# A change to a kernel

A Trainium2 kernel in raw Bass. Each change is traced through the code before it is run; then its result is given, and at the end why.

## The inputs

From the reference program:

~~~python
D_MODEL = 1024
BATCH = 1
SEQ = 256
DEPTH = 2
CTX_LEN = 256
GRID_W = 64
MIX_WIDTH = D_MODEL
A_WIDTH = MIX_WIDTH // 2
A_GROUPS = 4
A_GROUP_CH = A_WIDTH // A_GROUPS
A_CHUNK = 128
NA_HEADS = 8
NA_HEAD_DIM = (MIX_WIDTH - A_WIDTH) // NA_HEADS
NA_WIDTH = NA_HEADS * NA_HEAD_DIM
NA_WIN_ROWS = 8
NA_WIN_COLS = 16
O_NA_Q = 2 * A_WIDTH
O_NA_K = O_NA_Q + NA_WIDTH
O_NA_V = O_NA_K + NA_WIDTH
AB_IN_WIDTH = O_NA_V + NA_WIDTH
FN_WIDTH = MIX_WIDTH // 2
FN_GROUPS = 4
FN_GROUP_CH = FN_WIDTH // FN_GROUPS
GLA_HEADS = 4
GLA_VAL_WIDTH = MIX_WIDTH - FN_WIDTH
GLA_KEY_WIDTH = GLA_VAL_WIDTH // 2
GLA_DK = GLA_KEY_WIDTH // GLA_HEADS
GLA_DV = GLA_VAL_WIDTH // GLA_HEADS
GLA_LOW_RANK = 16
GLA_GATE_TEMP = 16.0
GLA_CHUNK = 64
O_Q = FN_WIDTH
O_K = O_Q + GLA_KEY_WIDTH
O_V = O_K + GLA_KEY_WIDTH
O_G = O_V + GLA_VAL_WIDTH
O_A = O_G + GLA_VAL_WIDTH
CD_IN_WIDTH = O_A + 2 * GLA_LOW_RANK
FFN_HIDDEN = -(-8 * D_MODEL // (3 * 256)) * 256
ROPE_BASE = 10000.0
RMS_EPS = 1e-6
def setup_inputs(seed=0):
    out = dict(first_inputs(seed))
    for name, value in second_inputs(seed + 1).items():
        if name != "x":
            out[name + "_2"] = value
    return out
def setup_inputs(seed=0):
    import zlib
    import numpy as np
    out = dict(_drawn_inputs(seed))
    spreads = {}
    factors = {'ab_sgu_norm_w': 4.17,
     'ab_sgu_b': 4.471,
     'ab_rel_bias': 4.228,
     'cd_decay_b_fwd': 5.575,
     'cd_decay_b_bwd': 6.329,
     'cd_head_norm_w': 4.107,
     'ev_ckv_gain_2': 6.802,
     'ev_sinks_2': 52.553,
     'od_pe_k_2': 37.632,
     'od_pe_v_2': 4.453}
    for name, (base, spread) in spreads.items():
        noise = np.random.default_rng([zlib.crc32(name.encode()), seed]).standard_normal(out[name].shape)
        drawn = base * np.exp(spread * noise) if base else spread * noise
        out[name] = jnp.asarray(drawn.astype(out[name].dtype))
    for name, factor in factors.items():
        out[name] = (out[name] * factor).astype(out[name].dtype)
    return out
~~~

## The kernel

This version passes the check below. Parts that the changes do not touch are left out, as marked.

~~~python
from contextlib import ExitStack
import math
import numpy as np
import concourse.bass as bass
from concourse import mybir
F32 = mybir.dt.float32
U32 = mybir.dt.uint32
F32R = mybir.dt.float32r
ALU = mybir.AluOpType
ACT = mybir.ActivationFunctionType
AX_X = mybir.AxisListType.X
P = 128
D = 1024
DC = D // P
SEQ = 256
CTX = 256
TT = SEQ + CTX
# ... lines 18 to 21 left out
NEG = -1e30
# ... lines 23 to 25 left out
TILES = 16
SLOT = TILES * P
RING = 6
# ... lines 29 to 44 left out
N_SMALL = _at
N_EARLY = COL["final_norm_w"][0]
ARENA = 25440
PASSES = 2
# ... lines 49 to 60 stand in the diff
FFN_AT = [SLOTS_ADA + 10 + 4]
FFN_AT.append(FFN_AT[0] + SLOTS_FFN + 8 + 4 + 4)
FFN_AT.append(FFN_AT[1] + SLOTS_FFN + 8 + 4 + 4 + 4)
HIGH_AHEAD, LOW_AHEAD = 3, 2
N_SLOTS = SLOTS_ADA + 10 + 4 + SLOTS_FFN + 8 + 4 + SLOTS_FFN + 8 + 4 + 8 + SLOTS_FFN + 7 + 4 + 4 + 8 + SLOTS_MOE
class Tally:
    def __init__(self):
        self.count, self.per, self.i = {}, {}, None
    def up(self, name, n=1):
        self.count[name] = self.count.get(name, 0) + n
        v = self.count[name]
        return v + self.i * self.per[name] if self.i is not None and name in self.per else v
    def enter(self, i, per):
        self.i, self.per, self.before = i, per, dict(self.count)
# ... lines 75 to 80 left out
def build(nc, stream, ada_stream, c_rows, small, x_t, ctx_t, mem_t, ab_bias, sgu, t5_bias, band_bias, cmp_bias, out):
    with ExitStack() as ctx:
        def sb(name, cols, dt=F32):
            return ctx.enter_context(nc.sbuf_tensor(name, [P, cols], dt))
        sems = {}
        def sem(name):
            if name not in sems:
                sems[name] = ctx.enter_context(nc.semaphore(name))
            return sems[name]
        with ExitStack() as plain:
            ring, hs, arena = (plain.enter_context(nc.sbuf_tensor(name, [P, cols], F32)) for name, cols in (
# ... lines 92 to 94 left out
        ring_part, hs_part = sb("ring_part", RING * SLOT, F32R), sb("h_part", DC * TT, F32R)
        arena_part = sb("arena_part", ARENA, F32R)
        xs = sb("x_stream", DC * TT)
        consts = sb("consts", N_SMALL)
        mod = sb("mod", 2 * 48 * 2)
        mod_scale = sb("mod_scale", 2 * 2 * DC * 2)
        silu_c = sb("silu_c", 2 * DC)
        rstd = sb("rstd", TT)
# ... lines 103 to 105 left out
        PS = [ctx.enter_context(nc.psum_tensor(f"bank{i}", [P, 512], F32)) for i in range(BANKS)]
        xv = xs[:, :].rearrange("p (c t) -> p c t", c=DC)
        hv = hs[:, :].rearrange("p (c t) -> p c t", c=DC)
        h_part = hs_part[:, :].rearrange("p (c t) -> p c t", c=DC)
        modv = mod[:, :].rearrange("p (l n s) -> p l n s", l=2, n=48)
# ... lines 111 to 116 left out
        def area(at, cols, pattern=None, **dims):
            assert at + cols <= ARENA, (at, cols)
            v = arena[:, at:at + cols]
            return v.rearrange(pattern, **dims) if pattern else v
        def part_area(at, cols, pattern=None, **dims):
            v = arena_part[:, at:at + cols]
            return v.rearrange(pattern, **dims) if pattern else v
        def shift(l, m, c, s):
            return modv[:, l, 24 * m + c, s:s + 1]
        def gain(l, m, c, s):
            return modv[:, l, 24 * m + 16 + c, s:s + 1]
        T5, BAND, CMPB = ARENA - 6656, ARENA - 2560, ARENA - 512
# ... lines 129 to 132 left out
        AT = T5 - 3 * STEP - 2048 - 1024 - 144
        pt_buf = [area(AT + 3 * STEP + 512 * i, 512) for i in range(4)]
        pt_cmp = [[area(AT + 3 * STEP + 2048 + 512 * t + 256 * u, 256) for u in range(2)] for t in range(2)]
        att_stats = area(AT + 3 * STEP + 3072, 144, "p (i k n) -> p i k n", i=3, k=3)
# ... lines 137 to 145 stand in the diff
        qT = area(4096, 2048, "p (c t) -> p c t", c=4)
# ... lines 147 to 156 stand in the diff
        act_high = part_area(6144, 2048, "p (f t) -> p f t", f=FB)
        down_acc = area(8192, 4096, "p (c t) -> p c t", c=DC)
        silu_buf = [area(12288 + 512 * i, 512) for i in range(2)]
        slot_high = [part_area(13312 + SLOT * i, SLOT) for i in range(2)]
        GA = 0
        def ga(cols, pattern=None, **dims):
# ... lines 163 to 252 left out
        def full(b):
            return sem(f"bank_full{b}")
        def free(b):
            return sem(f"bank_free{b}")
# ... lines 257 to 270 left out
            def next_bank(self):
                b = self.round % BANKS
                self.round += 1
                return self.fill(b)
# ... lines 275 to 291 left out
            def emptied(self):
                return self._nth(self.turn - 1)
            def filled(self):
                return self._nth(self.turn - 1) + 1
            def freed(self, turn):
                return free(self._turn(turn)[0]), self._nth(turn) + 1
# ... lines 298 to 347 left out
        def products(book, w, n_out, rhs, cols, kc=DC, ready=None):
# ... lines 349 to 361 left out
                            m.then_inc(sem("slots_used"), 1)
# ... lines 363 to 371 left out
                        m.then_inc(sem("slots_used"), 1)
                m.then_inc(full(b), 1)
        def token_products(book, w, lhs, tiles, n=2, cols=512):
            parts = w.slots(n)
            per = SLOT // cols
            for t in range(tiles):
                b = book.next_bank()
                book.eng.wait_ge(free(b), book.emptied())
                for k in range(DC):
                    s, j = k // per, k % per
                    m = nc.tensor.matmul(PS[b][:, 0:cols], lhs(k, t), parts[s][:, j * cols:(j + 1) * cols],
                                         start=k == 0, stop=k == DC - 1)
                    if j == 0 and ((s == 0 and t == 0) or (s > 0 and t == tiles - 1)):
                        m.then_inc(sem("slots_used"), 1)
                m.then_inc(full(b), 1)
        def sum_pe(book, name, at, cols, chunks=DC):
            b = book.next_bank()
            book.eng.wait_ge(free(b), book.emptied())
            for c in range(chunks):
                if name:
                    book.eng.wait_ge(sem(name), book.up(name))
                m = nc.tensor.matmul(PS[b][:, 0:cols], ones, at(c), start=c == 0, stop=c == chunks - 1)
            m.then_inc(full(b), 1)
        def root_act(book, cols, eps_at, n=D, to=None):
# ... lines 396 to 398 left out
            nc.scalar.activation(to, PS[b][:, 0:cols], ACT.Sqrt, bias=small_at("eps")[:, eps_at:eps_at + 1],
                                 scale=1.0 / n).then_inc(free(b), 1)
        def root_dve(book, cols, to=None):
            to = rstd[:, 0:cols] if to is None else to
            book.turn += 1
# ... lines 404 to 413 stand in the diff
            for c in range(DC):
                for s in range(sides):
                    t = slice(SEQ * s, SEQ * (s + 1))
                    book.eng.wait_ge(sem("scaled"), book.up("scaled"))
                    nc.scalar.activation(hv[:, c, t], hv[:, c, t], ACT.Identity, bias=shift(l, m, c, s))\
                        .then_inc(sem("h_ready"), 1)
        def rms_dve(book, l, m, sides, rooted=False):
            if not rooted:
                root_dve(book, SEQ * sides)
            for c in range(DC):
                for s in range(sides):
                    t = slice(SEQ * s, SEQ * (s + 1))
                    nc.vector.scalar_tensor_tensor(hv[:, c, t], xv[:, c, t], scalev[:, l, m, c, s:s + 1],
                                                   rstd[:, t], ALU.mult, ALU.mult).then_inc(sem("scaled"), 1)
        def residual_dve(book, l, m, sides, between=None):
            for c in range(DC):
                b = book.next_bank()
                book.eng.wait_ge(full(b), book.filled())
                for s in range(sides):
                    t = slice(SEQ * s, SEQ * (s + 1))
                    last = nc.vector.scalar_tensor_tensor(xv[:, c, t], PS[b][:, t], gain(l, m, c, s), xv[:, c, t],
                                                          ALU.mult, ALU.add)
                last.then_inc(free(b), 1)
                if between:
                    between(c)
# ... lines 439 to 447 left out
        def ln_act(book, n):
# ... lines 449 to 453 left out
                nc.scalar.activation(sqv[:, c, X2], xv[:, c, X2], ACT.Square).then_inc(sem("squared"), 1)
            root_act(book, SEQ, 1)
            for c in range(DC):
                book.eng.wait_ge(sem("scaled"), book.up("scaled"))
                nc.scalar.activation(xv[:, c, X2], xv[:, c, X2], ACT.Identity,
                                     bias=small_at("ln_b")[:, n * DC + c:n * DC + c + 1]).then_inc(sem("ln_ready"), 1)
        def ln_residual_dve(book, between=None):
# ... lines 461 to 467 left out
        def round_dve(book, high, value):
            nc.vector.tensor_copy(high, value).then_inc(sem("rounded"), 1)
            book.eng.wait_ge(sem("rounded"), book.up("rounded"))
        def low_dve(low, value, high):
            return nc.vector.tensor_tensor(low, value, high.bitcast(F32), ALU.subtract)
        def split_slot(book, n, i, used=None, per=RING):
            if used is not None:
                book.eng.wait_ge(sem("slots_used"), used if i is None else used + i * per)
            landed = 16 * (n // RING + 1)
            book.eng.wait_ge(sem(f"slot_landed{n % RING}"), landed if i is None else landed + i * (16 * per // RING))
# ... lines 478 to 494 stand in the diff
                    if c < DC:
                        nc.vector.scalar_tensor_tensor(hv[:, c, t], xv[:, c, t], scalev[:, l, m, c, s:s + 1],
                                                       rstd[:, t], ALU.mult, ALU.mult).then_inc(sem("scaled"), 1)
                for s in range(sides):
                    t = slice(SEQ * s, SEQ * (s + 1))
                    if c:
# ... lines 501 to 507 stand in the diff
            b = book.next_bank()
            book.eng.wait_ge(full(b), book.filled())
            nc.scalar.activation(mean[:, :], PS[b][:, X2], ACT.Identity, scale=1.0 / D).then_inc(free(b), 1)
            for c in range(DC):
                book.eng.wait_ge(sem("centred"), book.up("centred"))
                nc.scalar.activation(sqv[:, c, X2], xv[:, c, X2], ACT.Square).then_inc(sem("squared"), 1)
            root_act(book, SEQ, 1)
            biases = [small_at("ln_b")[:, n * DC + c:n * DC + c + 1] for c in range(DC)]
            for c in range(DC):
                book.eng.wait_ge(sem("scaled"), book.up("scaled"))
                nc.scalar.activation(in_high[:, c, X2], xv[:, c, X2], ACT.Identity, bias=biases[c])                    .then_inc(sem("in_high"), 1)
            for c in range(DC):
                book.eng.wait_ge(sem("in_split"), book.up("in_split"))
                nc.scalar.activation(xv[:, c, X2], xv[:, c, X2], ACT.Identity, bias=biases[c])                    .then_inc(sem("ln_ready"), 1)
        def ln_dve(book, n, split=False):
            book.turn += 1
            book.eng.wait_ge(*book.freed(book.turn - 1))
            for c in range(DC):
                nc.vector.tensor_tensor(xv[:, c, X2], xv[:, c, X2], mean[:, :], ALU.subtract)                    .then_inc(sem("centred"), 1)
            book.up("centred", DC)
            root_dve(book, SEQ)
            for c in range(DC + split):
                if c < DC:
                    nc.vector.scalar_tensor_tensor(xv[:, c, X2], xv[:, c, X2],
                                                   small_at("ln_g")[:, n * DC + c:n * DC + c + 1], rstd[:, X2],
                                                   ALU.mult, ALU.mult).then_inc(sem("scaled"), 1)
                if c and split:
                    book.eng.wait_ge(sem("in_high"), book.up("in_high"))
# ... lines 536 to 554 stand in the diff
                for _ in range(2):
                    pair.append(book.next_bank())
                    book.eng.wait_ge(free(pair[-1]), book.emptied())
                for k in range(DC):
                    book.eng.wait_ge(sem("in_split"), book.up("in_split"))
# ... lines 560 to 590 left out
        def ffn_block_dve(book, cols, nf, n, i, ahead, between=None):
# ... lines 592 to 619 left out
        def ffn_pe(book, w, low, cols):
# ... lines 621 to 628 left out
            ffn_block_pe(book, w, low, cols, FFN_REST)
        def ffn_act(book, cols):
            with nc.scalar.Fori(0, FFN_LOOPS) as i:
                book.enter(i, 16, {})
# ... lines 633 to 647 stand in the diff
            with nc.vector.Fori(0, FFN_LOOPS) as i:
                book.enter(i, 16, {"rounded": FB + SLOTS_BLOCK})
                ffn_block_dve(book, cols, FB, FFN_AT[j], i, SLOTS_BLOCK + 2, in_loop)
# ... lines 651 to 668 left out
        def score_at(n, cols, skip=0):
# ... lines 670 to 678 left out
        def attention_pe(book, steps):
            turned, outs = {}, []
# ... lines 681 to 836 left out
        def step(a, units, n, seg, scale, outs, extra=0, gate=None, mask=None, sink=None, joint=False, keep=None,
                 halves=True, copy_dve=False):
# ... lines 839 to 992 left out
        def _(pe):
# ... lines 994 to 998 left out
            def h_ready(sides):
                def ready(k):
                    pe.wait_ge(sem("h_ready"), bk.up("h_ready", sides))
                return ready
# ... lines 1003 to 1005 left out
            def out_products(mixed, sides, outs, kc=DC):
                for taken in outs:
                    pe.wait_ge(*bk.freed(taken))
                products(bk, w, DC, lambda k: mixed(k), SEQ * sides, kc)
# ... lines 1010 to 1018 left out
                        m.then_inc(sem("slots_used"), 1)
# ... lines 1020 to 1023 left out
            for c in range(DC):
                pe.wait_ge(sem("squared"), bk.up("squared"))
# ... lines 1026 to 1032 left out
            for n in range(TILES):
                columns, rows = PS[b][:, 2 * n:2 * n + 2], ada_row[0:2, n * P:(n + 1) * P]
                if n == 0:
                    nc.tensor.matmul(columns, rows, ident[0:2, 0:2], start=True, stop=True)
# ... lines 1037 to 1046 stand in the diff
                b = bk.next_bank()
                pe.wait_ge(free(b), bk.emptied())
                for t in range(4):
                    m = nc.tensor.matmul(PS[b][:, t * P:(t + 1) * P], v_tok[:, t, g * P:(g + 1) * P], sgu_w[:, g, :],
                                         start=True, stop=True)
# ... lines 1052 to 1061 stand in the diff
            marks["cd_normed"] = bk.count["h_ready"]
            products(bk, w, 2, h_x, SEQ)
            products(bk, w, 2, h_all, TT)
            products(bk, w, 4, h_x, SEQ)
# ... lines 1066 to 1068 left out
            low = small_at("w_lowrank", "p (c n) -> p c n", c=DC)
# ... lines 1070 to 1266 left out
                        m.then_inc(sem("slots_used"), 1)
# ... lines 1268 to 1357 left out
                            m.then_inc(sem("slots_used"), 1)
# ... lines 1359 to 1388 left out
                                m.then_inc(sem("slots_used"), 1)
# ... lines 1390 to 1423 left out
        def _(act):
            bk = Book(act)
            def to(dst, func=ACT.Copy, rows=slice(0, P), cols=TT, scale=1.0):
                b = bk.next_bank()
                act.wait_ge(full(b), bk.filled())
                nc.scalar.activation(dst, PS[b][rows, 0:cols], func, scale=scale).then_inc(free(b), 1)
            act.wait_ge(sem("small_landed"), 16)
            nc.scalar.activation(silu_c[:, :], small_at("c2"), ACT.Silu).then_inc(sem("silu_c_ready"), 1)
            act.wait_ge(sem("x_landed"), 32)
            squares_act(bk, TT, lambda c: None)
            root_act(bk, TT, 0)
            b = bk.next_bank()
            act.wait_ge(full(b), bk.filled())
            for j in range(4):
# ... lines 1438 to 1461 stand in the diff
                act.wait_ge(sem("act_step"), bk.up("act_step"))
            nc.scalar.activation(stats[:, 20:24], stats[:, 16:20], ACT.Sqrt, bias=small_at("eps")[:, 0:1],
# ... lines 1464 to 1478 stand in the diff
            for g in range(4):
# ... lines 1480 to 1565 left out
            def cross(n):
# ... lines 1567 to 1569 left out
                bk.turn += DC
                if n == 1:
                    ln_act_split(bk, n)
                else:
                    ln_act(bk, n)
            bk.up("in_split", 2 * DC)
            cross(1)
            ffn_act(bk, SEQ)
            ln_act(bk, 2)
            for c in range(8):
# ... lines 1580 to 1598 left out
            def split_high(n, i=None):
# ... lines 1600 to 1602 left out
                where, high = moe_slot(n)
# ... lines 1604 to 1660 left out
        def _(dve):
            bk = Book(dve)
            def to(dst, rows=slice(0, P), cols=TT):
                b = bk.next_bank()
                dve.wait_ge(full(b), bk.filled())
                nc.vector.tensor_copy(dst, PS[b][rows, 0:cols]).then_inc(free(b), 1)
# ... lines 1667 to 1672 left out
                                               nw[:, l, :, 0:sides], ALU.add, ALU.mult).then_inc(sem("mod_ready"), 1)
                dve.wait_ge(sem("mod_ready"), 2 * l + m + 1)
            def with_bias(values, biases):
                nc.vector.tensor_tensor(values, values, biases, ALU.add).then_inc(sem("dve_step"), 1)
                dve.wait_ge(sem("dve_step"), bk.up("dve_step"))
            ada_bv = ada_b.rearrange("p (l n s) -> p l n s", l=2, n=48)
            def ada_chunk(chunk, rows, junk, l, n, sides):
                if sides == 2:
                    if bk.count.get("junk_written"):
                        dve.wait_ge(sem("junk_written"), bk.count["junk_written"])
                    bk.up("junk_written")
                    nc.vector.scalar_tensor_tensor(junk, chunk, 1.0, rows[:, 1, :], ALU.mult, ALU.mult,
                                                   accum_out=modv[:, l, n, 1:2]).then_inc(sem("junk_written"), 1)
                nc.vector.scalar_tensor_tensor(chunk, chunk, 1.0, rows[:, 0, :], ALU.mult, ALU.mult,
                                               accum_out=modv[:, l, n, 0:1]).then_inc(sem("chunk_used"), 1)
            def first_chunks(begin, end):
                for k in range(begin, end):
                    l, n = ADA_FIRST[k]
                    dve.wait_ge(sem(f"chunk_landed{k % FIRST_RING}"), 16 * (k // FIRST_RING + 1))
                    ada_chunk(chunks_first[k % FIRST_RING], rows_first, junk_first, l, n, 2)
            def late_chunk(k):
                l, n = (ADA_OUT + ADA_LOOP + ADA_REST)[k]
                dve.wait_ge(sem(f"late_landed{k % LATE_RING}"), 16 * (k // LATE_RING + 1))
                ada_chunk(chunks_late[k % LATE_RING], rows_late, junk_late, l, n, 2 if n < 16 else 1)
# ... lines 1697 to 1699 left out
            dve.wait_ge(full(b), bk.filled())
            nc.vector.tensor_tensor(mod[:, 0:32], PS[b][:, 0:32], ada_b[:, 0:32], ALU.add).then_inc(free(b), 1)
# ... lines 1702 to 1724 stand in the diff
            for g in range(4):
                b = bk.next_bank()
                dve.wait_ge(full(b), bk.filled())
                in4 = PS[b][:, :].rearrange("p (t q) -> p t q", t=4)
                nc.vector.scalar_tensor_tensor(
                    gate_tmp.rearrange("p (t q) -> p t q", t=4), in4, small_at("sgu_norm_w")[:, g:g + 1],
                    sgu_b[:, g:g + 1, :].broadcast_to([P, 4, P]), ALU.mult, ALU.add).then_inc(free(b), 1)
# ... lines 1732 to 1746 stand in the diff
                    for s in range(sides):
                        t = slice(SEQ * s, SEQ * (s + 1))
                        ins = nc.vector.scalar_tensor_tensor(xv[:, c, t], down_acc[:, c, t], gain(l, 1, c, s),
# ... lines 1750 to 1771 stand in the diff
            bk.turn += 4 + 2 + 2 + 4
            for t in range(4):
                to(v_gla[:, t, :])
            to(lowT[0:32, :], rows=slice(0, 32))
# ... lines 1776 to 2109 left out
            acc_residual(moe_acc)
            ln_dve(bk, 5)
# ... lines 2112 to 2138 stand in the diff
                    .then_inc(sem(f"late_landed{k % LATE_RING}"), 16)
            pool.wait_ge(sem("h_ready"), marks["cd_normed"])
            pool.dma_start(xv[:, :, SEQ:TT], mem_t.rearrange("p (c t) -> p c t", c=DC)).then_inc(sem("mem_landed"), 16)
            for taken in marks["cd_done"]:
                pool.wait_ge(*taken)
            pool.dma_start(area(T5, 4096), t5_bias).then_inc(sem("bias_landed"), 16)
# ... lines 2145 to 2152 left out
        def _(sp):
            def load(n, i=None, per=0, at=None):
                v = n - RING + 2
                if i is not None:
                    v = v + i * per
                if n >= RING:
                    sp.wait_ge(sem("slots_used"), v)
# ... lines 2160 to 2165 stand in the diff
            groups = before // RING
            with nc.sync.Fori(0, groups - 1) as i:
                for n in range(RING, 2 * RING):
                    load(n, i, RING, at=n + i * RING)
# ... lines 2170 to 2174 left out
            sp.wait_ge(sem("passes_known"), 1)
# ... lines 2176 to 2193 left out
        f, before = slice(512 * b, 512 * b + 512), slice(512 * b - 512, 512 * b)
# ... lines 2195 to 2280 left out
    for name, (at, w) in COL.items():
# ... lines 2282 to 2285 left out
    c_rows = np.broadcast_to(np.concatenate([i["c"][0], i["c_ctx"]])[None, :], (P, 2 * D))
# ... lines 2287 to 2289 left out
    tiles = [_by_row(i["ada_w"][0][:, 0:2048]), _by_column(w[:, 0:512]), _by_row(w[:, 512:1024]),
             _by_column(w[:, 1024:2048]), _by_row(w[:, 2048:2560])]
# ... lines 2292 to 2322 left out
    flat, at = stream.transpose(0, 2, 1, 3), 0
# ... lines 2324 to 2333 left out
    ab_bias = np.where(ok, rb, np.float32(NEG)).reshape(8, 2, P, SEQ).transpose(2, 0, 1, 3).reshape(P, -1)
    sgu = np.concatenate([i["ab_sgu_w"][0].transpose(2, 0, 1).reshape(P, -1),
                          np.broadcast_to(i["ab_sgu_b"][0].reshape(1, -1), (P, 512))], 1)
# ... lines 2337 to 2348 left out
def kernel(**inputs):
# ... lines 2350 to 2354 left out
    for name, a in zip(_NAMES, arrays):
        given[f"in_{name}"] = a
        args.append(nc.dram_tensor(f"in_{name}", a.shape, F32, kind="ExternalInput").ap())
# ... lines 2358 to 2361 left out
~~~

## The check

Each version is built for the chip and then run in the instruction-level simulator with its race detector on. The run must end, and the outputs must be finite and agree with the reference within bounds. A version can fail by a data race, a semaphore race, a deadlock, NaN or inf, wrong values, a read of memory that it has not written, or a refusal by the build. The simulator fills memory that was never written with NaN and refuses most reads of bytes that still belong to an earlier tile.

## Change 1, to the kernel above

~~~diff
--- before.py
+++ after.py
@@ -49,12 +49,15 @@
 MB = FE // P // FB
 LN_EVENTS = 6 * DC
 SLOTS_ADA = 16 * DC // TILES
-ADA_FIRST = [(0, n) for n in range(16, 48)]
-ADA_OUT = [(1, n) for n in range(12)]
-ADA_LOOP = [(1, n) for n in range(16, 46)]
-ADA_REST = [(1, n) for n in (12, 13, 14, 15, 46, 47)]
+ADA_FIRST = [(0, n) for n in range(16, 40)]
+ADA_OUT = [(1, n) for n in range(7, 15)]
+LOOP_TWO, LOOP_ONE = 3, 6
+ADA_LOOP = [divmod(40 + LOOP_TWO * i + j, 48) if j < LOOP_TWO else (1, 16 + LOOP_ONE * i + j - LOOP_TWO)
+            for i in range(5) for j in range(LOOP_TWO + LOOP_ONE)]
+ADA_REST = [(1, n) for n in (15, 46, 47)]
 ADA_CHUNKS = ADA_FIRST + ADA_OUT + ADA_LOOP + ADA_REST
-FIRST_RING, LATE_RING = 4, 3
+FIRST_RING, LATE_RING = 3, 3
+AB_AT = SLOTS_ADA
 SLOTS_FFN = FC * 3 * DC // TILES
 SLOTS_MOE = EXPERTS * (FE // P) * 3 * DC // TILES
 SLOTS_EXPERT = SLOTS_MOE // EXPERTS
@@ -137,9 +140,9 @@
         sqv = area(0, DC * TT, "p (c t) -> p c t", c=DC)
         ada_row = area(4096, 2048)
         CHUNK = 1024
-        rows_first, rows_late = (area(at, 2048, "p (s k) -> p s k", s=2) for at in (11264, 17920))
-        junk_first, junk_late = area(13312, CHUNK), area(19968, CHUNK)
-        chunks_first = [area(14336 + CHUNK * i, CHUNK) for i in range(FIRST_RING)]
+        rows_first, rows_late = (area(at, 2048, "p (s k) -> p s k", s=2) for at in (20320, 17920))
+        junk_first, junk_late = area(10240, CHUNK), area(19968, CHUNK)
+        chunks_first = [area(22368 + CHUNK * i, CHUNK) for i in range(FIRST_RING)]
         chunks_late = [area(20992 + CHUNK * i, CHUNK) for i in range(LATE_RING)]
         uT = area(0, 2048, "p (g t) -> p g t", g=4)
         v_tok = area(2048, 2048, "p (t c) -> p t c", t=4)
@@ -147,10 +150,16 @@
         kT = area(6144, 2048, "p (c t) -> p c t", c=4)
         v_att = area(8192, 2048, "p (t c) -> p t c", t=4)
         gate_tmp = area(10240, 512)
-        v_junk = area(10752, 512)
-        ab_biasv = area(T5, 4096, "p (h q k) -> p h q k", h=8, q=2)
-        sgu_w = area(T5 + 4096, 512, "p (g q) -> p g q", g=4)
-        sgu_b = area(T5 + 4608, 512, "p (g q) -> p g q", g=4)
+        v_junk = rstd[:, :]
+        AB_BIAS = ARENA - 5120
+        ab_biasv = area(AB_BIAS, 4096, "p (h q k) -> p h q k", h=8, q=2)
+        sgu_w = area(AB_BIAS + 4096, 512, "p (g q) -> p g q", g=4)
+        sgu_b = area(AB_BIAS + 4608, 512, "p (g q) -> p g q", g=4)
+        ab_high = part_area(11264, 4096, "p (c t) -> p c t", c=DC)
+        mixed_high = part_area(4096, 4096, "p (c t) -> p c t", c=DC)
+        ab_slot_high = [part_area(15360 + SLOT * i, SLOT) for i in range(2)]
+        out_slot_high = [part_area(SLOT * i, SLOT) for i in range(2)]
+        sq_out = area(8192, DC * TT, "p (c t) -> p c t", c=DC)
         in_high = part_area(0, 4096, "p (c t) -> p c t", c=DC)
         act_buf = area(17408, 512)
         act_low = part_area(4096, 2048, "p (f t) -> p f t", f=FB)
@@ -404,10 +413,11 @@
             book.eng.wait_ge(*book.freed(book.turn - 1))
             nc.vector.reciprocal(to, to).then_inc(sem("dve_step"), 1)
             book.eng.wait_ge(sem("dve_step"), book.up("dve_step"))
-        def squares_act(book, cols, ready):
+        def squares_act(book, cols, ready, sq=None):
+            sq = sqv if sq is None else sq
             for c in range(DC):
                 ready(c)
-                nc.scalar.activation(sqv[:, c, 0:cols], xv[:, c, 0:cols], ACT.Square).then_inc(sem("squared"), 1)
+                nc.scalar.activation(sq[:, c, 0:cols], xv[:, c, 0:cols], ACT.Square).then_inc(sem("squared"), 1)
         def rms_act(book, l, m, sides, ready):
             squares_act(book, SEQ * sides, ready)
             root_act(book, SEQ * sides, 0)
@@ -478,17 +488,31 @@
             at, high = slice(n % RING * SLOT, (n % RING + 1) * SLOT), slot_high[n % 2]
             round_dve(book, high, ring[:, at])
             low_dve(ring_part[:, at], ring[:, at], high).then_inc(sem("slot_split"), 1)
-        def rms_split_act(book, l, m, sides, ready):
-            squares_act(book, SEQ * sides, ready)
+        def slot_high_act(book, n, highs, fresh=False):
+            if not fresh:
+                book.eng.wait_ge(sem("slots_used"), n)
+            book.eng.wait_ge(sem(f"slot_landed{n % RING}"), 16 * (n // RING + 1))
+            nc.scalar.activation(highs[n % 2], ring[:, n % RING * SLOT:(n % RING + 1) * SLOT], ACT.Copy)\
+                .then_inc(sem("slot_rounded"), 1)
+        def slot_low_dve(book, n, highs):
+            at = slice(n % RING * SLOT, (n % RING + 1) * SLOT)
+            book.eng.wait_ge(sem("slot_rounded"), book.up("slot_rounded"))
+            low_dve(ring_part[:, at], ring[:, at], highs[n % 2]).then_inc(sem("slot_split"), 1)
+        def rms_split_act(book, l, m, sides, ready, sq=None):
+            squares_act(book, SEQ * sides, ready, sq)
             root_act(book, SEQ * sides, 0)
+            shift_high_act(book, l, m, sides, in_high)
+        def shift_high_act(book, l, m, sides, high):
             for c in range(DC):
                 for s in range(sides):
                     t = slice(SEQ * s, SEQ * (s + 1))
                     book.eng.wait_ge(sem("scaled"), book.up("scaled"))
-                    nc.scalar.activation(in_high[:, c, t], hv[:, c, t], ACT.Identity, bias=shift(l, m, c, s))\
+                    nc.scalar.activation(high[:, c, t], hv[:, c, t], ACT.Identity, bias=shift(l, m, c, s))\
                         .then_inc(sem("in_high"), 1)
-        def rms_split_dve(book, l, m, sides):
-            root_dve(book, SEQ * sides)
+        def rms_split_dve(book, l, m, sides, high=None, rooted=False):
+            high = in_high if high is None else high
+            if not rooted:
+                root_dve(book, SEQ * sides)
             for c in range(DC + 1):
                 for s in range(sides):
                     t = slice(SEQ * s, SEQ * (s + 1))
@@ -501,7 +525,7 @@
                         book.eng.wait_ge(sem("in_high"), book.up("in_high"))
                         ins = nc.vector.scalar_tensor_tensor(h_part[:, c - 1, t], hv[:, c - 1, t],
                                                              shift(l, m, c - 1, s),
-                                                             in_high[:, c - 1, t].bitcast(F32), ALU.add, ALU.subtract)
+                                                             high[:, c - 1, t].bitcast(F32), ALU.add, ALU.subtract)
                 if c:
                     ins.then_inc(sem("in_split"), 1)
         def ln_act_split(book, n):
@@ -536,19 +560,64 @@
                     nc.vector.scalar_tensor_tensor(h_part[:, c - 1, X2], xv[:, c - 1, X2],
                                                    small_at("ln_b")[:, n * DC + c - 1:n * DC + c],
                                                    in_high[:, c - 1, X2].bitcast(F32), ALU.add, ALU.subtract)                        .then_inc(sem("in_split"), 1)
-        def split_product(book, w, out_ap, high, low, start, stop, tile=None):
+        def split_product(book, w, out_ap, high, low, start, stop, tile=None, highs=None):
             first = w.t % TILES == 0 if tile is None else tile == 0
             if first:
                 book.eng.wait_ge(sem("slot_split"), book.up("slot_split"))
             n, at = w.t // TILES, (w.t % TILES if tile is None else tile) * P
             w.t += tile is None
-            w_high = slot_high[n % 2][:, at:at + P]
+            w_high = (highs or slot_high)[n % 2][:, at:at + P]
             w_low = ring_part[:, n % RING * SLOT + at:n % RING * SLOT + at + P]
             m = nc.tensor.matmul(out_ap, w_high, high, start=start, stop=False)
             if first:
                 m.then_inc(sem("slots_used"), 1)
             nc.tensor.matmul(out_ap, w_high, low, start=False, stop=False)
             return nc.tensor.matmul(out_ap, w_low, high, start=False, stop=stop)
+        def split_products(book, w, n_out, high, low, cols, highs, ready="in_split"):
+            pair = []
+            for n in range(2):
+                pair.append(book.next_bank())
+                book.eng.wait_ge(free(pair[-1]), book.emptied())
+            for k in range(DC):
+                book.eng.wait_ge(sem(ready), book.up(ready))
+                for n, b in enumerate(pair):
+                    m = split_product(book, w, PS[b][:, 0:cols], high[:, k, 0:cols], low[:, k, 0:cols],
+                                      k == 0, k == DC - 1, tile=n * DC + k, highs=highs)
+                    if k == DC - 1:
+                        m.then_inc(full(b), 1)
+            w.t += TILES
+            more_split_products(book, w, n_out - 2, high, low, cols, highs)
+        def more_split_products(book, w, n_out, high, low, cols, highs):
+            for n in range(n_out):
+                b = book.next_bank()
+                book.eng.wait_ge(free(b), book.emptied())
+                for k in range(DC):
+                    m = split_product(book, w, PS[b][:, 0:cols], high[:, k, 0:cols], low[:, k, 0:cols],
+                                      k == 0, k == DC - 1, highs=highs)
+                m.then_inc(full(b), 1)
+        def split_token_products(book, w, high, low, tiles, highs, n=2):
+            banks = []
+            for t in range(tiles):
+                banks.append(book.next_bank())
+                book.eng.wait_ge(free(banks[-1]), book.emptied())
+            per = DC // n
+            for k in range(DC):
+                r, j = w.t // TILES, k % per
+                if j == 0:
+                    book.eng.wait_ge(sem("slot_split"), book.up("slot_split"))
+                w_high = highs[r % 2][:, j * 512:(j + 1) * 512]
+                w_low = ring_part[:, r % RING * SLOT + j * 512:r % RING * SLOT + (j + 1) * 512]
+                for t, b in enumerate(banks):
+                    x_high, x_low = (x[:, k, t * P:(t + 1) * P] for x in (high, low))
+                    m = nc.tensor.matmul(PS[b][:, :], x_high, w_high, start=k == 0, stop=False)
+                    if j == 0 and t == 0:
+                        m.then_inc(sem("slots_used"), 1)
+                    nc.tensor.matmul(PS[b][:, :], x_high, w_low, start=False, stop=False)
+                    m = nc.tensor.matmul(PS[b][:, :], x_low, w_high, start=False, stop=k == DC - 1)
+                    if k == DC - 1:
+                        m.then_inc(full(b), 1)
+                if j == per - 1:
+                    w.t += TILES
         def ffn_block_pe(book, w, low, cols, nf, first_use=False):
             pair = []
             if first_use:
@@ -633,15 +702,13 @@
                 ffn_block_act(book, cols, FB)
                 book.leave(FFN_LOOPS)
             ffn_block_act(book, cols, FFN_REST)
-        def ffn_begin_dve(book, j, cols, more=None):
+        def ffn_begin_dve(book, j, cols, more=None, clear=True, at=(1, 4)):
             def between(c):
                 if more:
                     more(c)
-                if c == 1:
-                    split_slot(book, FFN_AT[j], None)
-                elif c == 4:
-                    split_slot(book, FFN_AT[j] + 1, None)
-                elif c == 2:
+                if c in at:
+                    split_slot(book, FFN_AT[j] + at.index(c), None)
+                elif c == 2 and clear:
                     nc.vector.memset(down_acc[:, :, 0:cols], 0.0)
             return between
         def ffn_dve(book, j, cols, in_loop=None, in_rest=None):
@@ -1037,10 +1104,10 @@
                 else:
                     m = nc.tensor.transpose(columns, rows, ident[0:2, 0:2])
             m.then_inc(full(b), 1)
-            products(bk, w, 4, h_all, TT, ready=h_ready(2))
-            token_products(bk, w, lambda k, t: hv[:, k, t * P:(t + 1) * P], 4)
-            products(bk, w, 8, h_all, TT)
-            token_products(bk, w, lambda k, t: hv[:, k, t * P:(t + 1) * P], 4)
+            split_products(bk, w, 4, ab_high, h_part, TT, ab_slot_high)
+            split_token_products(bk, w, ab_high, h_part, 4, ab_slot_high)
+            more_split_products(bk, w, 8, ab_high, h_part, TT, ab_slot_high)
+            split_token_products(bk, w, ab_high, h_part, 4, ab_slot_high)
             pe.wait_ge(sem("ab_landed"), 48)
             pe.wait_ge(sem("v_normed"), bk.up("v_normed", 4))
             for g in range(4):
@@ -1052,10 +1119,9 @@
                 m.then_inc(full(b), 1)
             for taken in bk.all_freed(bk.turn - 16, 12):
                 pe.wait_ge(*taken)
-            outs = attention_pe(bk, ab_steps())
-            pe.wait_ge(sem("sgu_ready"), bk.up("sgu_ready", 4))
-            out_products(h_all, 2, outs)
-            sum_pe(bk, "squared", lambda c: sqv[:, c, :], TT)
+            attention_pe(bk, ab_steps())
+            split_products(bk, w, DC, mixed_high, h_part, TT, out_slot_high, ready="mixed_split")
+            sum_pe(bk, "squared", lambda c: sq_out[:, c, :], TT)
             ffn_pe(bk, w, h_part, TT)
             sum_pe(bk, "squared", lambda c: sqv[:, c, :], TT)
             products(bk, w, 4, h_x, SEQ, ready=h_ready(2))
@@ -1438,24 +1504,24 @@
                 m = nc.scalar.activation(ada_row[0:2, j * 512:(j + 1) * 512], PS[b][32 * j:32 * j + 2, :], ACT.Copy)
             m.then_inc(free(b), 1)
             bk.turn += 1
-            act.wait_ge(sem("mod_ready"), 1)
             def silu_rows(rows, times):
                 act.wait_ge(sem("c_rows_landed"), 16 * times)
                 nc.scalar.activation(rows, rows, ACT.Silu).then_inc(sem("c_rows_ready"), 1)
-            def rms_shift(l, m, sides):
-                for c in range(DC):
-                    for s in range(sides):
-                        t = slice(SEQ * s, SEQ * (s + 1))
-                        act.wait_ge(sem("scaled"), bk.up("scaled"))
-                        nc.scalar.activation(hv[:, c, t], hv[:, c, t], ACT.Identity, bias=shift(l, m, c, s))\
-                            .then_inc(sem("h_ready"), 1)
-            rms_shift(0, 0, 2)
+            slot_high_act(bk, AB_AT, ab_slot_high, fresh=True)
+            act.wait_ge(sem("mod_ready"), 1)
+            shift_high_act(bk, 0, 0, 2, ab_high)
+            slot_high_act(bk, AB_AT + 1, ab_slot_high, fresh=True)
             silu_rows(rows_first, 1)
             for g in range(4):
                 to(uT[:, g, :], ACT.Gelu_apprx_tanh)
+                if g == 1:
+                    slot_high_act(bk, AB_AT + 2, ab_slot_high)
+            slot_high_act(bk, AB_AT + 3, ab_slot_high)
+            slot_high_act(bk, AB_AT + 4, ab_slot_high)
             for t in range(4):
                 to(v_tok[:, t, :], ACT.Gelu_apprx_tanh)
             act.wait_ge(*bk.freed(bk.turn - 1))
+            slot_high_act(bk, AB_AT + 5, ab_slot_high)
             for t in range(4):
                 nc.scalar.activation(v_junk, v_tok[:, t, :], ACT.Square, accum_out=stats[:, 16 + t:17 + t])\
                     .then_inc(sem("act_step"), 1)
@@ -1464,15 +1530,27 @@
                                  scale=1.0 / 512).then_inc(sem("v_root"), 1)
             for c in range(4):
                 to(qT[:, c, :])
+                if c == 1:
+                    slot_high_act(bk, AB_AT + 6, ab_slot_high)
+            for n in range(7, 10):
+                slot_high_act(bk, AB_AT + n, ab_slot_high)
             bk.turn += 4 + 4 + 4
             act.wait_ge(sem("ab_landed"), 48)
+            act.wait_ge(sem("sgu_ready"), 4)
+            slot_high_act(bk, AB_AT + 10, out_slot_high, fresh=True)
+            slot_high_act(bk, AB_AT + 11, out_slot_high, fresh=True)
             attention_act(bk, ab_steps())
+            act.wait_ge(*bk.freed(bk.turn - 1))
+            for c in range(DC):
+                nc.scalar.activation(mixed_high[:, c, :], hv[:, c, :], ACT.Copy).then_inc(sem("mixed_high"), 1)
+            slot_high_act(bk, AB_AT + 12, out_slot_high)
+            slot_high_act(bk, AB_AT + 13, out_slot_high)
             silu_rows(rows_late, 2)
             bk.turn += DC
             last = lambda c: act.wait_ge(*bk.freed(bk.turn - DC + c))
             added = lambda c: act.wait_ge(sem("ffn_added"), bk.up("ffn_added"))
             act.wait_ge(sem("mod_ready"), 2)
-            rms_split_act(bk, 0, 1, 2, last)
+            rms_split_act(bk, 0, 1, 2, last, sq_out)
             ffn_act(bk, TT)
             act.wait_ge(sem("mod_ready"), 4)
             rms_act(bk, 1, 0, 2, added)
@@ -1702,23 +1780,34 @@
             dve.wait_ge(*bk.freed(bk.turn - 1))
             mod_scaled(0, 0)
             dve.wait_ge(sem("x_landed"), 32)
-            rms_dve(bk, 0, 0, 2, rooted=True)
+            slot_low_dve(bk, AB_AT, ab_slot_high)
+            rms_split_dve(bk, 0, 0, 2, ab_high, rooted=True)
+            slot_low_dve(bk, AB_AT + 1, ab_slot_high)
             bk.turn += 4 + 4
             dve.wait_ge(sem("c_rows_ready"), 1)
-            first_chunks(0, 20)
+            for n in range(2, 7):
+                first_chunks(3 * n - 6, 3 * n - 3)
+                slot_low_dve(bk, AB_AT + n, ab_slot_high)
             dve.wait_ge(sem("v_root"), bk.up("v_root"))
             nc.vector.reciprocal(stats[:, 20:24], stats[:, 20:24]).then_inc(sem("dve_step"), 1)
             dve.wait_ge(sem("dve_step"), bk.up("dve_step"))
             for t in range(4):
                 nc.vector.tensor_scalar(v_tok[:, t, :], v_tok[:, t, :], stats[:, 20 + t:21 + t], None, ALU.mult)\
                     .then_inc(sem("v_normed"), 1)
-            first_chunks(20, 32)
+            first_chunks(15, 18)
+            slot_low_dve(bk, AB_AT + 7, ab_slot_high)
+            first_chunks(18, 21)
+            bk.turn += 4
+            for c in range(2):
+                to(kT[:, c, :])
+            slot_low_dve(bk, AB_AT + 8, ab_slot_high)
+            first_chunks(21, 24)
             dve.wait_ge(sem("chunk_used"), len(ADA_FIRST))
-            with_bias(modv[:, 0, 16:48, :], ada_bv[:, 0, 16:48, :])
+            with_bias(modv[:, 0, 16:40, :], ada_bv[:, 0, 16:40, :])
             mod_scaled(0, 1)
-            bk.turn += 4
-            for c in range(4):
+            for c in range(2, 4):
                 to(kT[:, c, :])
+            slot_low_dve(bk, AB_AT + 9, ab_slot_high)
             for t in range(4):
                 to(v_att[:, t, :])
             dve.wait_ge(sem("ab_landed"), 48)
@@ -1732,15 +1821,21 @@
                 dve.wait_ge(*bk.freed(bk.turn - 1))
                 nc.vector.tensor_tensor(hv[:, g, :], gate_tmp, uT[:, g, :], ALU.mult).then_inc(sem("sgu_ready"), 1)
                 dve.wait_ge(sem("sgu_ready"), bk.up("sgu_ready"))
+            slot_low_dve(bk, AB_AT + 10, out_slot_high)
+            slot_low_dve(bk, AB_AT + 11, out_slot_high)
             attention_dve(bk, ab_steps())
+            for c in range(DC):
+                dve.wait_ge(sem("mixed_high"), bk.up("mixed_high"))
+                low_dve(h_part[:, c, :], hv[:, c, :], mixed_high[:, c, :]).then_inc(sem("mixed_split"), 1)
             nc.vector.memset(junk_late[:, 0:1], 0.0).then_inc(sem("late_room"), 1)
             def out_chunks(c):
                 if c == 0:
                     dve.wait_ge(sem("c_rows_ready"), 2)
-                if c < 6:
-                    late_chunk(2 * c)
-                    late_chunk(2 * c + 1)
-            residual_dve(bk, 0, 0, 2, between=ffn_begin_dve(bk, 0, TT, out_chunks))
+                elif c in (1, 3):
+                    slot_low_dve(bk, AB_AT + 12 + c // 2, out_slot_high)
+                for k in ((0, 1), (2,), (3, 4), (), (5,), (6,), (7,), ())[c]:
+                    late_chunk(k)
+            residual_dve(bk, 0, 0, 2, between=ffn_begin_dve(bk, 0, TT, out_chunks, clear=False, at=(4, 5)))
             rms_split_dve(bk, 0, 1, 2)
             def ffn_residual(l, sides):
                 for c in range(DC):
@@ -1750,22 +1845,35 @@
                                                              xv[:, c, t], ALU.mult, ALU.add)
                     ins.then_inc(sem("ffn_added"), 1)
                 dve.wait_ge(sem("ffn_added"), bk.up("ffn_added", DC))
+            mod_flat = mod[:, :].rearrange("p (n s) -> p n s", s=2)
             def loop_chunks(f, i):
-                for j in ((0, 1), (2,), (3, 4), (5,))[f]:
+                for j in ((0, 1), (2, 3, 4), (5, 6), (7, 8))[f]:
                     k = len(ADA_OUT) + j
-                    dve.wait_ge(sem(f"late_landed{k % LATE_RING}"), i * 32 + 16 * (k // LATE_RING + 1))
-                    nc.vector.scalar_tensor_tensor(
-                        chunks_late[k % LATE_RING], chunks_late[k % LATE_RING], 1.0, rows_late[:, 0, :], ALU.mult, ALU.mult,
-                        accum_out=modv[:, 1, bass.ds(i * 6 + ADA_LOOP[j][1], 1), 0]).then_inc(sem("chunk_used"), 1)
+                    chunk = chunks_late[k % LATE_RING]
+                    dve.wait_ge(sem(f"late_landed{k % LATE_RING}"), i * 48 + 16 * (k // LATE_RING + 1))
+                    if j < LOOP_TWO:
+                        at = bass.ds(i * LOOP_TWO + 40 + j, 1)
+                        dve.wait_ge(sem("junk_written"), i * LOOP_TWO + bk.count["junk_written"] + j)
+                        nc.vector.scalar_tensor_tensor(junk_late, chunk, 1.0, rows_late[:, 1, :], ALU.mult, ALU.mult,
+                                                       accum_out=mod_flat[:, at, 1]).then_inc(sem("junk_written"), 1)
+                    else:
+                        at = bass.ds(i * LOOP_ONE + 48 + 16 + j - LOOP_TWO, 1)
+                    nc.vector.scalar_tensor_tensor(chunk, chunk, 1.0, rows_late[:, 0, :], ALU.mult, ALU.mult,
+                                                   accum_out=mod_flat[:, at, 0]).then_inc(sem("chunk_used"), 1)
             def rest_chunks(f, i):
-                for k in ((42, 43, 44), (45, 46, 47))[f]:
-                    late_chunk(k)
-                if f == 1:
+                if f == 0:
+                    bk.up("junk_written", 5 * LOOP_TWO)
+                    late_chunk(len(ADA_OUT + ADA_LOOP))
+                else:
+                    late_chunk(len(ADA_OUT + ADA_LOOP) + 1)
+                    late_chunk(len(ADA_OUT + ADA_LOOP) + 2)
                     dve.wait_ge(sem("chunk_used"), len(ADA_CHUNKS))
+                    with_bias(modv[:, 0, 40:48, :], ada_bv[:, 0, 40:48, :])
                     with_bias(modv[:, 1, 0:16, :], ada_bv[:, 1, 0:16, :])
                     with_bias(modv[:, 1, 16:48, 0], ada_bv[:, 1, 16:48, 0])
                     mod_scaled(1, 0)
                     mod_scaled(1, 1, 1)
+            dve.wait_ge(sem("cleared"), 1)
             ffn_dve(bk, 0, TT, loop_chunks, rest_chunks)
             ffn_residual(0, 2)
             rms_dve(bk, 1, 0, 2)
@@ -2112,27 +2220,24 @@
         @block.gpsimd
         def _(pool):
             pool.dma_start(consts[:, 0:N_EARLY], small[:, 0:N_EARLY]).then_inc(sem("small_landed"), 16)
-            pool.dma_start(xv[:, :, 0:SEQ], x_t.rearrange("p (c t) -> p c t", c=DC)).then_inc(sem("x_landed"), 16)
-            pool.dma_start(xv[:, :, SEQ:TT], ctx_t.rearrange("p (c t) -> p c t", c=DC)).then_inc(sem("x_landed"), 16)
             pool.wait_ge(sem("slots_used"), 6)
-            pool.dma_start(area(11264, 2048), c_rows).then_inc(sem("c_rows_landed"), 16)
-            def first_chunk(k):
+            pool.dma_start(area(20320, 2048), c_rows).then_inc(sem("c_rows_landed"), 16)
+            for k in range(len(ADA_FIRST)):
                 if k >= FIRST_RING:
                     pool.wait_ge(sem("chunk_used"), k - FIRST_RING + 1)
                 pool.dma_start(chunks_first[k % FIRST_RING], ada_stream[k, :, :])\
                     .then_inc(sem(f"chunk_landed{k % FIRST_RING}"), 16)
-            for k in range(16):
-                first_chunk(k)
-            pool.dma_start(area(T5 + 4096, 1024), sgu).then_inc(sem("ab_landed"), 16)
-            pool.dma_start(area(T5, 4096), ab_bias).then_inc(sem("ab_landed"), 16)
-            for k in range(16, 24):
-                first_chunk(k)
-            pool.dma_start(consts[:, N_EARLY:], small[:, N_EARLY:]).then_inc(sem("ab_landed"), 16)
-            for k in range(24, len(ADA_FIRST)):
-                first_chunk(k)
+                if k == 12:
+                    pool.dma_start(consts[:, N_EARLY:], small[:, N_EARLY:]).then_inc(sem("ab_landed"), 16)
+            pool.wait_ge(sem("chunk_used"), len(ADA_FIRST))
+            pool.dma_start(area(AB_BIAS + 4096, 1024), sgu).then_inc(sem("ab_landed"), 16)
+            pool.dma_start(area(AB_BIAS, 4096), ab_bias).then_inc(sem("ab_landed"), 16)
             pool.wait_ge(sem("late_room"), 1)
             pool.dma_start(area(17920, 2048), c_rows).then_inc(sem("c_rows_landed"), 16)
             for k in range(len(ADA_CHUNKS) - len(ADA_FIRST)):
+                if k == len(ADA_OUT):
+                    pool.wait_ge(sem("in_split"), 2 * DC)
+                    nc.gpsimd.memset(down_acc[:, :, :], 0.0).then_inc(sem("cleared"), 1)
                 if k >= LATE_RING:
                     pool.wait_ge(sem("chunk_used"), len(ADA_FIRST) + k - LATE_RING + 1)
                 pool.dma_start(chunks_late[k % LATE_RING], ada_stream[len(ADA_FIRST) + k, :, :])\
@@ -2160,6 +2265,8 @@
                 at = n if at is None else at
                 sp.dma_start(ring[:, n % RING * SLOT:(n % RING + 1) * SLOT], stream[at, :, :])\
                     .then_inc(sem(f"slot_landed{n % RING}"), 16)
+            sp.dma_start(xv[:, :, 0:SEQ], x_t.rearrange("p (c t) -> p c t", c=DC)).then_inc(sem("x_landed"), 16)
+            sp.dma_start(xv[:, :, SEQ:TT], ctx_t.rearrange("p (c t) -> p c t", c=DC)).then_inc(sem("x_landed"), 16)
             for n in range(RING):
                 load(n)
             before = N_SLOTS - SLOTS_MOE
~~~

### Trace

1. The diff in order.
- Constants: ADA_FIRST has 24 chunks, ADA_OUT 8, ADA_LOOP 45, ADA_REST 3. FIRST_RING is 3 and AB_AT is 8.
- Areas: rows_first 20320, chunks_first 22368, junk_first 10240, v_junk on rstd, AB_BIAS 20320, ab_high 11264, mixed_high 4096, ab_slot_high 15360 and 17408, out_slot_high 0 and 2048, sq_out 8192.
- Helpers: squares_act takes sq. slot_high_act/slot_low_dve use slot_rounded and slot_split. shift_high_act takes a destination, and rms_split_dve takes the `high` that it subtracts.
- PE helpers: split_products, more_split_products, split_token_products.
- ffn_begin_dve: clear and at.
- PE: AB products become split; the output product waits mixed_split.
- ACT and DVE: slot roundings interleaved, mixed_high/mixed_split, new chunk schedule, wait on cleared.
- Pool: new chunk order, memset of down_acc. SP: loads x.

2. Do the areas fit? chunks_first ends at 22368+3072=25440, and AB_BIAS+5120=25440, which equals ARENA. Bias DMAs over rows_first and chunks_first follow `pool.wait_ge(sem("chunk_used"), len(ADA_FIRST))`, which is 24, the last chunk's own increment. That closes it.

3. v_junk is now rstd, 512 columns. DVE readers of rstd increment "scaled", and ACT has waited all 16 in shift_high_act before the v squares. The next reader comes after root_act on ACT. No clash.

4. Slots. The split products consume 4/2=2, then 2, then 8/2=4, then 2: slots 8 to 17. The output takes 4: 18 to 21. FFN_AT[0]=8+10+4=22 agrees. First trip: n=8 and 9, fresh, use highs 0 and 1. Slot 10 waits slots_used>=10, so slot 9's first matmul has completed and slot 8's reads are over; matmuls complete in order by the Trainium skill's TensorE page. Slot 17 waits 17, so slot 16 has started and slot 15 is finished. Slots 18 and 19 land on uT and v_tok after `act.wait_ge(sem("sgu_ready"), 4)`; DVE had consumed uT and the banks read from v_tok. Slot 20 waits 20, meaning slot 19 started. All ordered.

5. Could the roundings deadlock? Slot 16's rounding waits slots_used>=16, that is slot 15 started. This needs slot_low 15, which DVE does before taking kT 0 and 1. DVE's slot_low 16 follows those two copies and PE can reach slot 15 with them freed. Slot 17 waits 17, and PE starts slot 16 once slot_low 16 has run; its four banks can be had while kT 2 and 3 are still held, if BANKS is 8 (its line is not printed). Slot 18 and 19 lows follow the gates, and their highs wait for sgu_ready and for their slots to land. No cycle seen.

6. Late chunks. junk_written is 24 after the first phase and 32 after ADA_OUT (all eight have n<16). Loop trip i waits 32+3i+j: 32,33,34, middle 38.., last 44,45,46. The rest phase ups 15 to 47. late_landed: 9 chunks per trip over 3 rings is 48 per trip, matching `i * 48`. Columns: 40+3i+j runs 40..54, that is (0,40..47) and (1,0..6); 64+6i+j' runs 64..93, that is (1,16..45). With ADA_OUT 7..14 and ADA_REST 15,46,47 every column is filled before with_bias.

7. down_acc and sq_out share 8192..12288. The Pool memset waits in_split>=16. The first AB norm gives 8, the norm (0,1) gives 8. The sixteenth follows root_dve, hence PE's read of sq_out. DVE waits cleared before ffn_dve. Ordered. Chunks 0..7, which the residual needs, are issued before that wait, so no cycle either.

8. Counts of semaphores whose totals the change moves. h_ready loses 16, and PE loses the matching `ready=h_ready(2)`; marks["cd_normed"] is taken from PE's count, so it follows. in_split gains 8 from `rms_split_dve(bk, 0, 0, 2, ab_high, rooted=True)`. Who counts it? PE does in split_products through `book.up(ready)`, 8 ups, so the FFN waits on PE stay right. Does ACT?

9. ACT waits on in_split only in ln_act_split in the printed code. Its count is brought up by hand: `bk.up("in_split", 2 * DC)` just before `cross(1)`. This line is outside every hunk. It adds 16, the two split norms that preceded FFN 0 and FFN 1 before the change. Could the 16 have had slack? If fewer increments had preceded it, ACT's last wait of 24 would never be met. So in the passing code 16 is no overcount; were it too small, the pass would have had the race itself. After the change 24 precede. No new ACT code ups in_split: shift_high_act ups "scaled", slot_high_act ups nothing, the mixed_high loop ups nothing.

10. Follow cross(1) now. ACT's waits are 17..24, while in_split already stands at 24 before ln_dve's split begins, and its own increments are 25..32. All eight waits are empty. They guard
`nc.scalar.activation(xv[:, c, X2], xv[:, c, X2], ACT.Identity, bias=biases[c])`, which writes xv in place, against DVE's read of `xv[:, c-1, X2]` for h_part.

11. Does another edge order them? DVE's order is scaled c, then the wait on in_high, then the low of c-1. ACT waits all eight "scaled" before its in-place loop. The eighth scaled comes after the lows of chunks 0..5 in DVE's queue, so those reads are ordered. The lows of chunks 6 and 7 come after it. DVE's wait on in_high orders them after ACT's in_high writes, but nothing holds ACT's write of xv[6] and xv[7] until they have read. In time ACT does six other activations first, so the values may well come out right, yet no semaphore orders the accesses.

12. Remaining places. The FFN splits at c=4,5 write slot_high 13312..17408 after attention_dve, and the ab slot highs there are long read. mixed_high over qT and kT waits the last freed bank. attention's left-out lines cannot be judged further. Operands are SBUF fp32 or F32R, and the Pool memset is in SBUF.

13. Weighing: the hand-kept in_split count on ACT is 8 short from the new norm, so the waits pass early and the in-place writes of xv chunks 6 and 7 are unordered with DVE's reads, on every schedule. Nothing found earlier in the kernel fails. The forecast is a data race reported in the cross(1) layer norm. The chief doubt is whether a left-out ACT line adjusts in_split.

Verdict before the run: it fails with a data race (chance of passing: 12 in 100).

### Result

The version deadlocked.

~~~text
DeadlockException: Deadlock detected!
simulate(): machine quiescent with 40 timeline(s) still parked — deadlock:
  core 0 I-1107: parked on SemWait { wait: SyncWait { sync_type: semaphore, id: 117, ant_name: Some("slot_split"), wait_mode: sem_ge_imm, wait_value: Some(13), wait_reg: None }, receive_overhead_ns: 29 }
  core 0 I-1124: parked on Devi
~~~

## Trying a fix

The message, cut at I-1124, shows a wait for slot_split 13. Slot 8's low is the first increment, so 13 is slot 20's; PE is likely the waiter, before slot 20's first matmul. That low sits in `out_chunks` at c == 1, behind the wait at c == 0 for c_rows_ready 2. ACT gives this in `silu_rows(rows_late, 2)`, queued behind `slot_high_act(bk, AB_AT + 13, out_slot_high)`, which waits for slots_used 21, the increment of slot 20's first matmul: a cycle. The added rounding of slot 21 set it off. A repair must put the silu ahead of that rounding; swapping the two keeps DVE's chunk order. Steps 9 to 11 found a second fault, hidden here: ACT's in_split count must start at 24.

~~~diff
--- before.py
+++ after.py
@@ -1545,6 +1545,6 @@
                 nc.scalar.activation(mixed_high[:, c, :], hv[:, c, :], ACT.Copy).then_inc(sem("mixed_high"), 1)
             slot_high_act(bk, AB_AT + 12, out_slot_high)
+            silu_rows(rows_late, 2)
             slot_high_act(bk, AB_AT + 13, out_slot_high)
-            silu_rows(rows_late, 2)
             bk.turn += DC
             last = lambda c: act.wait_ge(*bk.freed(bk.turn - DC + c))
@@ -1651,5 +1651,5 @@
                 else:
                     ln_act(bk, n)
-            bk.up("in_split", 2 * DC)
+            bk.up("in_split", 3 * DC)
             cross(1)
             ffn_act(bk, SEQ)
~~~

The silu then needs slot 20's rounding ahead of it, which waits for slots_used 20 (slot 19's first matmul), and the second c_rows load, which follows late_room, and late_room waits for mixed_high, already issued by ACT. DVE passes c == 0, lowers slot 20, PE starts it and slot 21 can be rounded. With 24, ACT's waits in cross(1) become 25 to 32, the layer norm's own increments. The risk is a left-out line that already adjusts in_split, or a race in the attention lines that the deadlock hid; a pass is likely. Chance of passing: 80 in 100.

The patched version passed the check.

The run confirms the order and counts of both hunks together in the simulator; the patched version was not run on a chip. The swap cures the cycle. Slot 21's rounding now waits for the second `c_rows` load. Lowering slot 20 at c == 0, ahead of `dve.wait_ge(sem("c_rows_ready"), 2)`, would also break it, so the sentence "A repair must put the silu ahead of that rounding" was too strict; that other order was not run. No run tested the `in_split` hunk alone.

## Why change 1 failed

The rule comes from the code: a wait never ends when its own increment stands behind it, directly or through other engines' waits. Before the change no slot rounding stood ahead of this silu on ACT. A chip would hang too; the Trainium skill's page on debugging hangs lists unsatisfiable semaphore waits as a cause. For the count kept by hand, the rule is that it must include every increment given earlier, unless something else orders the accesses that the wait guards.

The trace in hindsight. Step 5 asked about deadlock but stopped at "Slot 18 and 19 lows follow the gates". Its "No cycle seen" was written without following slots 20 and 21. Step 4 closed slot 20 with "All ordered", which speaks of buffer reuse and not of progress, and never took slot 21. Step 7's "no cycle either" holds for the wait that it weighed, Pool's on `in_split`, but it did not list the wait for `c_rows_ready` that stands before chunk 0 on DVE. Setting ACT's order of slot 20, slot 21 and `silu_rows(rows_late, 2)` against DVE's `if c == 0` wait shows the ring in printed lines. Step 13's "Nothing found earlier in the kernel fails" is therefore false.

Steps 8 to 11 named a second fault, the ACT count of `in_split` left at 2 * DC. The deadlock comes first, so no run reached it unmended. The patched version counts 3 * DC and ends, so the doubt in step 13 about a left-out line that adds the missing 8 falls away: with such a line the last wait would be for 40 and only 32 increments would have come by then. That the short count would be reported as a race is likely, but not run.

To carry over. When slot preparation is spread over several engines' queues, follow every slot to the last one, writing for each the wait value, the increment that meets it and what stands before that increment on its own queue, unrelated waits such as a row's silu included.
